# A change to a kernel

A Trainium2 kernel in Tile. Each change is traced through the code before it is run; then its result is given, and at the end why.

## The inputs

From the reference program:

~~~python
D_MODEL = 1024
BATCH = 1
SEQ = 512
DEPTH = 1
D_MIX = D_MODEL
D_RET = D_MIX // 2
D_POOL = D_MIX - D_RET
RET_HEADS = 8
RET_HEAD_DIM = D_RET // RET_HEADS
RET_CHUNK = 128
ROPE_BASE = 10000.0
POOL_WINDOWS = (2, 4, 8, 16)
POOL_GROUPS = len(POOL_WINDOWS)
POOL_GROUP_DIM = D_POOL // POOL_GROUPS
D_IN_PROJ = 4 * D_RET + D_POOL
N_EXPERTS = 32
TOP_K = 4
D_EXPERT = D_MODEL
SWIGLU_LIMIT = 7.0
SWIGLU_ALPHA = 1.702
PLE_DIM = 256
NORM_EPS = 1e-5
GN_EPS = 1e-5
CHUNK = 64
ROPE_THETA = 10000.0
RMS_EPS = 1e-6
NEG_INF = -1e30
A_HEADS = 8
A_HEAD_DIM = 64
A_WIDTH = A_HEADS * A_HEAD_DIM
IDX_HEADS = 8
IDX_DIM = 64
IDX_ROPE_DIM = 32
TOPK_MAX = 256
SPARSE_Q_BLOCK = 32
B_HEADS = 8
B_NOPE_DIM = 64
B_ROPE_DIM = 32
B_QK_DIM = B_NOPE_DIM + B_ROPE_DIM
B_V_DIM = 64
B_WIDTH = B_HEADS * B_V_DIM
Q_LORA = 384
KV_LORA = 256
DENSE_Q_BLOCK = 128
D_MIX_2 = A_WIDTH + B_WIDTH
_drawn_inputs = setup_inputs
def setup_inputs(seed=0):
    out = dict(first_inputs(seed))
    for name, value in second_inputs(seed + 1).items():
        if name != "x":
            out[name + "_2"] = value
    return out
def setup_inputs(seed=0):
    import zlib
    import numpy as np
    out = dict(_drawn_inputs(seed))
    spreads = {}
    factors = {'expert_b_gate_up': 5.548,
     'expert_b_down': 6.203,
     'norm_ple_w': 8.0,
     'norm_gain_2': 6.672,
     'a_q_norm_2': 8.0,
     'a_k_norm_2': 8.0,
     'b_q_latent_norm_2': 8.0,
     'b_kv_latent_norm_2': 8.0,
     'b_q_norm_2': 8.0,
     'b_k_norm_2': 8.0}
    for name, (base, spread) in spreads.items():
        noise = np.random.default_rng([zlib.crc32(name.encode()), seed]).standard_normal(out[name].shape)
        drawn = base * np.exp(spread * noise) if base else spread * noise
        out[name] = __import__('jax').numpy.asarray(drawn.astype(out[name].dtype))
    for name, factor in factors.items():
        out[name] = (out[name] * factor).astype(out[name].dtype)
    return out
~~~

## The kernel

This version passes the check below. Parts that the changes do not touch are left out, as marked.

~~~python
import math
from contextlib import ExitStack
import numpy as np
import concourse.bass as bass
import concourse.tile as tile
from concourse import mybir
F32 = mybir.dt.float32
F32R = mybir.dt.float32r
BF16 = mybir.dt.bfloat16
I32 = mybir.dt.int32
U32 = mybir.dt.uint32
AF = mybir.ActivationFunctionType
ALU = mybir.AluOpType
AX = mybir.AxisListType
S = 512
D = 1024
NE = 32
TOPK = 4
CAP = 96
FEW = 64
LESS = [i >= 2 and (i % 2 == 0 or i == 31) for i in range(NE)]
NT = 4
# ... lines 23 to 29 stand in the diff
DENSE = 2.0
DENSE_ON = 0.7
CHOSEN = 1.5
WARM = 10
GUESS, STEP = 2667363328, 1.58454729
ORDER = ((0, 2, 4, 6, 1, 3, 5, 7), (0, 2, 1, 3, 4, 6, 5, 7), (0, 1, 2, 3, 4, 5, 6, 7))
def const_tables():
    f32 = np.float32
    t = {}
    p = np.arange(128)
    t["ident"] = np.eye(128, dtype=f32)
    t["before"] = (p[:, None] < p[None, :]).astype(f32)
    t["ones"] = np.ones((128, 128), f32)
    t["iota"] = np.broadcast_to(p.astype(f32), (128, 128))
    inv = f32(10000.0) ** (-np.arange(32, dtype=f32) / f32(32))
# ... lines 45 to 51 stand in the diff
    t["key"] = np.broadcast_to((NE - 1 - e + np.where(e == 0, 2 ** 17, np.where(e == 1, 2 ** 16, 0))).astype(f32), (128, NE))
    ranks = np.zeros(NE, f32)
    ranks[[i for i in range(NE) if not LESS[i]] + [i for i in range(NE) if LESS[i]]] = np.arange(NE)
    t["ranks"] = np.broadcast_to(np.concatenate([ranks, ranks + NE]), (128, 2 * NE))
    t["second"] = (NE * (p[:, None] // NE)).astype(f32)
    t["caps"] = np.broadcast_to(np.where(LESS, FEW, CAP).astype(f32), (128, NE))
    lg = np.log1p(-np.power(2.0, -5.0 - np.arange(8)))
# ... lines 59 to 66 left out
    mq = np.zeros((128, NT, 4), f32)
# ... lines 68 to 72 left out
    late = ("ident", "hneg", "mq", "mk")
    cols, parts, o = {}, ([], []), [0, 0]
# ... lines 75 to 85 left out
    for gi, w in enumerate((2, 4, 8, 16)):
# ... lines 87 to 94 left out
    pos = np.arange(S, dtype=f32)
    tabs = []
    for d in (64, 32):
        half = d // 2
        fr = np.power(f32(10000.0), -np.arange(half, dtype=f32) * f32(2.0) / f32(d)).astype(f32)
        ang = (pos[:, None] * fr[None, :]).astype(f32).astype(np.float64)
        for f in (np.cos, np.sin):
# ... lines 102 to 107 stand in the diff
        self.n = 0
        self.fills = []
        self.ne = NE
    def name(self, s):
        self.n += 1
        return f"{s}_{self.n}"
    def next(self, ring):
        ring.append(ring.pop(0))
        return ring[-1]
    def wchunk(self, src, k, n, dst=None, **kw):
        return self.split(self.load(src, k, n), k, n, dst, **kw)
    def load(self, src, k, n, parts=1):
        raw = self.next(self.wr).tile([128, k, n], F32, tag="wr", name="wr")
# ... lines 121 to 123 left out
    def split(self, raw, k, n, dst=None, parts=1, after=None):
# ... lines 125 to 136 left out
    def mm3(self, out, a, b, first, last):
        mm = self.nc.tensor.matmul
        mm(out, a[0], b[0], start=first, stop=False)
        mm(out, a[1], b[0], start=False, stop=False)
        mm(out, a[0], b[1], start=False, stop=last)
# ... lines 142 to 146 left out
        nc.vector.tensor_single_scalar(i, w.bitcast(I32), 1, op=ALU.logical_shift_right)
# ... lines 148 to 167 left out
        self.nc.sync.dma_start(t, bass.AP(tensor=src.tensor, offset=src.offset, ap=[[0, 128], [1, n]]))
        return t
    def transpose4(self, src, i0=0, n=4, m=128, pool=None):
        ps = (pool or self.tr).tile([128, n, m], F32, tag="tr", name="tr")
        for j in range(n):
            self.nc.tensor.transpose(ps[:, j, :], src[0:m, (i0 + j) * 128:(i0 + j + 1) * 128], self.c["ident"][0:m, 0:m])
        return ps
# ... lines 175 to 178 left out
    def split_in(self, ps, dst, sl, which="hl"):
        dh, dl = dst
        if "h" in which:
            self.nc.scalar.activation(dh[:, :, sl], ps, AF.Copy)
        if "l" in which:
            self.nc.vector.tensor_tensor(out=dl[:, :, sl], in0=ps, in1=dh[:, :, sl].bitcast(F32), op=ALU.subtract)
# ... lines 185 to 190 left out
    def tok(self, t):
        return slice(t * 128, t * 128 + 128)
# ... lines 193 to 203 left out
        for pair in ((0, 1), (2, 3)):
            ps = {t: self.mm.tile([128, 512], F32, tag="mm", name="mm") for t in pair}
# ... lines 206 to 231 left out
    def drain(self, gen=None):
# ... lines 233 to 243 left out
        for half in res:
            ps = self.mm.tile([128, 512], F32, tag="mm", name="mm")
# ... lines 246 to 254 left out
    def rows(self, t):
        return [t[:, k, :] for k in range(t.shape[1])]
    def run(self):
        tc, nc, I = self.tc, self.nc, self.I
        with ExitStack() as g:
            self.con = g.enter_context(tc.tile_pool(name="con", bufs=1))
            self.dr = g.enter_context(tc.tile_pool(name="dr", bufs=1, space=bass.MemoryType.DRAM))
            self.h = self.con.tile([128, NT, D], F32, name="h")
            self.hn_d = self.dr.tile([S, D], F32, name="hn_d")
            self.y_d = self.dr.tile([S, D], F32, name="y_d")
            self.x2_d = self.dr.tile([S, D], F32, name="x2_d")
            wr = g.enter_context(tc.tile_pool(name="wr", bufs=2))
            wh = g.enter_context(tc.tile_pool(name="wh", bufs=2))
            with ExitStack() as a:
                wr2 = a.enter_context(tc.tile_pool(name="wr2", bufs=3))
                self.wr = [wr2, wr, wr2, wr, wr2]
                self.wh = [wh] * 2
                self.rp = a.enter_context(tc.tile_pool(name="rp", bufs=1))
                self.junk = self.rp.tile([128, D], BF16, name="junk")
                with ExitStack() as f:
# ... lines 275 to 282 stand in the diff
                self.back(f)
    def psum(self, f, name, mm, tr, **more):
        PS = bass.MemoryType.PSUM
        self.mm = f.enter_context(self.tc.tile_pool(name="mm" + name, bufs=mm, space=PS))
        self.tr = f.enter_context(self.tc.tile_pool(name="tr" + name, bufs=tr, space=PS))
    def angles(self, P):
        nc, I, c = self.nc, self.I, self.c
# ... lines 290 to 302 left out
        rem, parts = 2 * math.pi, []
        for _ in range(3):
# ... lines 305 to 321 left out
        h, half = x.shape[1], x.shape[3]
# ... lines 323 to 327 left out
    def front(self, f):
        tc, nc, I = self.tc, self.nc, self.I
        self.psum(f, "f", 4, 4)
        P = f.enter_context(tc.tile_pool(name="fs", bufs=1))
        B8 = f.enter_context(tc.tile_pool(name="f8", bufs=4))
        A = f.enter_context(tc.tile_pool(name="fp", bufs=1))
        T2 = f.enter_context(tc.tile_pool(name="f2", bufs=2))
# ... lines 335 to 338 left out
        ps = self.tr.tile([128, 512], F32, tag="tr", name="tr")
# ... lines 340 to 342 left out
        raw = {}
        xs = [T4.tile([128, D], F32, tag="t4", name="xt") for _ in range(NT)]
        gain = T4.tile([128, D], F32, tag="t4", name="g_mix")
        first, last = slice(0, 512), slice(512, D)
# ... lines 347 to 354 left out
        raw[0] = self.load(self.wsrc(w, 0, 4, 1024, 512), 4, 512, 2)
# ... lines 356 to 359 left out
        raw[4] = self.load(self.wsrc(w, 4, 4, 1024, 512), 4, 512, 2)
# ... lines 361 to 367 left out
        for half, ts in ((0, (0, 1)), (1, (0, 1)), (0, (2, 3)), (1, (2, 3))):
# ... lines 369 to 386 left out
        def rope(dst, is_k):
            def ep(t, ps):
# ... lines 389 to 393 left out
                tp = self.transpose4(flat)
# ... lines 395 to 403 left out
        self.linear(w, 1024, 512, acts, keep(v), raw=raw)
# ... lines 405 to 407 left out
        ys = []
        def retain():
            st = {}
            for n in range(1, NT):
                ps = self.tr.tile([128, 4, 128], F32, tag="tr", name="tr")
# ... lines 413 to 423 left out
            for n in range(NT):
                tl = self.tok(n)
                sc = T4.tile([128, 2, 4, 128], F32, tag="t4", name="sc")
                pss = [self.tr.tile([128, 4, 128], F32, tag="tr", name="tr") for _ in range(2)]
                for hp in range(4):
                    for par in range(2):
                        rows = slice(64 * par, 64 * par + 64)
# ... lines 431 to 434 left out
                yps = self.tr.tile([128, 8, 64], F32, tag="tr", name="tr")
# ... lines 436 to 467 left out
                ps = self.tr.tile([128, 4, 128], F32, tag="tr", name="tr")
# ... lines 469 to 481 left out
                ps = self.tr.tile([128, 512], F32, tag="tr", name="tr")
# ... lines 483 to 507 left out
        def turned(t, half):
            o = slice(512 * half, 512 * half + 512)
            yield
            ps = self.transpose4(self.h[:, t, :], 4 * half)
            nc.scalar.activation(hT[t][:, 4 * half:4 * half + 4, :], ps, AF.Copy)
            self.sumsq(self.h[:, t, o], s2[t][half])
            yield
            if half:
                nc.scalar.dma_start(self.y_d[self.tok(t), :], self.h[:, t, :])
                yield from self.router(t, hT[t], s2[t], hg[t], R)
# ... lines 518 to 533 left out
        nc, I, c, C = self.nc, self.I, self.c, self.rp
# ... lines 535 to 550 left out
    def router(self, t, hT, s2, hg, T):
# ... lines 552 to 559 left out
        lp = self.tr.tile([128, 512], F32, tag="tr", name="tr")
# ... lines 561 to 574 left out
        gs = T.tile([128, 1], F32, tag="gs", name="gs")
        nc.scalar.activation(ge, tv[:, 0:4], AF.Exp, bias=nm, accum_out=gs)
        nc.vector.reciprocal(gs, gs)
        nc.vector.tensor_scalar(ge, ge, gs, None, op0=ALU.mult)
# ... lines 579 to 588 left out
        pp = self.tr.tile([128, 512], F32, tag="tr", name="tr")
        for a in range(t + 1):
            nc.tensor.matmul(pp[:, 0:NE], bf["before" if a == t else "ones"], mask[:, a, :], start=(a == 0), stop=(a == t))
# ... lines 592 to 594 left out
    def tokens(self, cols, n):
        tok = self.c["tok"].rearrange("p (a t) -> p a t", a=2)
# ... lines 597 to 606 left out
    def slots(self, i0, n, T, late=None):
        for t3 in self.slots_by(i0, n, T, self.tr.tile([128, 512], F32, tag="tr", name="tr"), late):
            pass
        return t3
    def slots_by(self, i0, n, T, ps, late=None):
        nc, c = self.nc, self.c
        pre = "m" if late is None else "o"
        by, cols = (self.by_e, self.tcols0) if i0 == 0 and late is None else (self.by_i, self.tcols)
        for j in range(n):
            i = i0 + j
            for t in range(NT):
                at = by[:, t, 0, i:i + 1]
                oh = T.tile([128, 128], BF16, tag="oh", name="oh", bufs=10)
                if late is None:
                    k = 2 if LESS[i] else 1
                    row = self.bf["iota"][:, None, 0:128 // k].to_broadcast([128, k, 128 // k])
                    nc.vector.tensor_scalar(oh.rearrange("p (k m) -> p k m", k=k), row, at, None, op0=ALU.is_equal)
                else:
                    nc.vector.tensor_scalar(oh, c["iota"], float((FEW if LESS[i] else CAP) + CAP * late), at, op0=ALU.add, op1=ALU.is_equal)
                nc.tensor.matmul(ps[:, j * 5:j * 5 + 5], oh, cols[:, t, i, :], start=(t == 0), stop=(t == NT - 1))
            yield
        tb = T.tile([128, n, 5], F32, tag="tb", name="tb")
        nc.vector.tensor_copy(tb, ps[:, 0:n * 5].rearrange("p (e c) -> p e c", c=5))
        v = T.tile([128, n], F32, tag="sv", name="sv")
        z = T.tile([128, n], F32, tag="sz", name="sz")
        gi = T.tile([128, n], I32, tag=pre + "gi", name="gi")
        gt = T.tile([128, n], F32, tag=pre + "gt", name="gt")
        nc.vector.scalar_tensor_tensor(out=v, in0=tb[:, :, 0], scalar=16.0, in1=tb[:, :, 1], op0=ALU.mult, op1=ALU.add)
        nc.vector.tensor_scalar(z, v, 0.0, c["far"], op0=ALU.is_equal, op1=ALU.mult)
        nc.vector.scalar_tensor_tensor(out=v, in0=v, scalar=-1.0, in1=z, op0=ALU.add, op1=ALU.add)
        nc.vector.tensor_copy(gi, v)
        nc.vector.tensor_tensor(out=gt, in0=tb[:, :, 2], in1=tb[:, :, 3], op=ALU.add)
        nc.vector.tensor_tensor(out=gt, in0=gt, in1=tb[:, :, 4], op=ALU.add)
        yield gi, gt
    def arrange(self, P, T, sel):
        nc, c = self.nc, self.c
        cp = self.tr.tile([128, 512], F32, tag="tr", name="tr")
        for t in range(NT):
            nc.tensor.matmul(cp[:, 0:NE], self.bf["ones"], self.mask[:, t, :], start=(t == 0), stop=(t == NT - 1))
        key = P.tile([128, NE], F32, name="key")
        own = P.tile([128, NE], F32, name="own")
        rank = P.tile([128, 3], F32, name="rank")
        nc.vector.scalar_tensor_tensor(out=key, in0=cp[:, 0:NE], scalar=float(NE), in1=c["key"], op0=ALU.mult, op1=ALU.add)
        nc.vector.tensor_tensor(out=own, in0=key, in1=c["sel"], op=ALU.mult)
# ... lines 651 to 657 stand in the diff
        kp = self.tr.tile([128, 512], F32, tag="tr", name="tr")
        nc.tensor.matmul(kp[:, 0:NE], rank[0:NE, 0:1].to_broadcast([NE, 128]), perm[0:NE, 0:NE], start=True, stop=True)
        ki = P.tile([128, NE], I32, name="ki")
        nc.vector.tensor_copy(ki, kp[:, 0:NE])
        self.order = P.tile([128, NE], I32, name="order")
        nc.vector.tensor_scalar(self.order, ki, NE - 1, NE - 1, op0=ALU.bitwise_and, op1=ALU.bitwise_xor)
# ... lines 664 to 671 left out
        tp = self.tr.tile([128, 512], F32, tag="tr", name="tr")
        for t in range(NT):
            nc.tensor.transpose(tp[0:64, self.tok(t)], self.by_e[:, t].rearrange("p a e -> p (a e)"), c["ident"])
        bt = T.tile([128, S], F32, tag="ag", name="by_t")[0:64]
        nc.scalar.activation(bt, tp[0:64, :], AF.Copy)
        bp = self.tr.tile([128, NT, 2, NE], F32, tag="tr", name="tr")
        for t in range(NT):
            nc.tensor.matmul(bp[:, t].rearrange("p a e -> p (a e)"), bt[:, self.tok(t)], perm, start=True, stop=True)
        nc.vector.tensor_copy(self.by_i, bp)
        self.gates(self.by_i[:, :, 1], self.tcols, NE, T)
    def moe(self, f, Q):
        tc, nc, I, c = self.tc, self.nc, self.I, self.c
# ... lines 684 to 699 stand in the diff
        tabs = {}
        X = {}
# ... lines 702 to 746 stand in the diff
                for n in range(2):
                    bias(n, True)
            for c0 in range(0, 8, 2):
                w = raw.pop(0) if raw else self.load(src(c0 * 128, 256).rearrange("o (k p) n -> p (o k) n", p=128), 2, 1024)
                for kk in range(2):
                    k = c0 + kk
                    hi, lo = self.next(parts)
                    if raw:
                        nc.vector.tensor_copy(hi[:, 0:1], tabs[0][1])
                    nc.scalar.activation(hi, w[:, kk], AF.Copy)
                    nc.vector.tensor_tensor(out=lo, in0=w[:, kk], in1=hi.bitcast(F32), op=ALU.subtract)
                    if few:
                        for part in (hi, lo):
                            for n in range(2):
                                nc.tensor.matmul(ps[:, n, :], pair[2][:, k, :], part[:, n * 512:n * 512 + 512],
                                                 start=k == 0 and part is hi, stop=k == 7 and part is lo)
                                if bias is not None and k == 0 and part is hi:
                                    bias(n, False)
                    else:
                        for n in range(2):
# ... lines 767 to 773 stand in the diff
                    raw = T.tile([128, 1024], F32, tag="gs", name="raw")[:, 0:512]
                    both = T.tile([128, 2, 512], F32R, tag="gs", name="both")
                    hi, lo = both[:, 0], both[:, 1]
                    nc.sync.dma_start(raw, src(k * 128, 128, n * 512, 512))
                    nc.scalar.activation(hi, raw, AF.Copy)
                    nc.vector.tensor_tensor(out=lo, in0=raw, in1=hi.bitcast(F32), op=ALU.subtract)
                    self.mm3(ps[:, n, :], (pair[0][:, k, :], pair[1][:, k, :]), (hi, lo), first and k == 0, last and k == 7)
        wgu, wdn = I["expert_w_gate_up"][0], I["expert_w_down"][0]
        def glu(gt, up):
            def clamp(g, u):
                nc.vector.tensor_scalar(gt, g, 7.0, None, op0=ALU.min)
                nc.vector.tensor_scalar(up, u, 7.0, -7.0, op0=ALU.min, op1=ALU.max)
            return (clamp, lambda: nc.scalar.activation(gt, gt, AF.Gelu_apprx_sigmoid),
                    lambda: nc.vector.scalar_tensor_tensor(out=up, in0=up, scalar=1.0, in1=gt, op0=ALU.add, op1=ALU.mult))
        def clamped(ps, half, p):
# ... lines 789 to 814 stand in the diff
            y = ys[0:m, self.n % 2, :]
            nc.scalar.activation(y, ps.rearrange("p a n -> p (a n)"), AF.Copy, scale=gate[0:m])
            for o in range(0, m, m // n):
                nc.gpsimd.indirect_dma_start(out=self.y_d[:, :], out_offset=bass.IndirectOffsetOnAxis(ap=rows[0:m // n], axis=0),
                                             in_=y[o:o + m // n], in_offset=None, bounds_check=S - 1, oob_is_err=False,
                                             compute_op=ALU.add)
        at = {}
        def expert(e):
            if e < 2:
                return bass.ds(e, 1)
# ... lines 825 to 847 stand in the diff
            gt_d = self.dr.tile([rounds, CAP, NE], F32, name="gt_d")
            most = nc.values_load(self.beyond[0:1, NE:NE + 1], min_val=0, max_val=S)
            with tc.If(most > 0):
                for r in range(rounds):
                    for e0 in range(0, NE, 8):
                        gi, gt = self.slots(e0, 8, Q, r)
                        for d, a in ((gi_d, gi), (gt_d, gt)):
                            nc.sync.dma_start(d[r, :, e0:e0 + 8], a[0:CAP])
                with tc.For_i(0, NE, 1) as i:
                    here = nc.values_load(self.beyond[0:1, bass.ds(i, 1)], min_val=0, max_val=S)
                    es = bass.ds(nc.values_load(self.order[0:1, bass.ds(i, 1)], min_val=0, max_val=NE - 1), 1)
                    for r in range(rounds):
                        with tc.If(here > CAP * r):
                            gi = T.tile([CAP, 1], I32, tag="rgi", name="ogi")
                            gt = T.tile([CAP, 1], F32, tag="rgt", name="ogt")
                            for d, a in ((gi_d, gi), (gt_d, gt)):
                                nc.sync.dma_start(a, d[r, :, bass.ds(i, 1)])
                            x = T.tile([128, 1024], F32, tag="gs", name="ox")[0:CAP]
                            nc.gpsimd.memset(x, 0.0)
# ... lines 867 to 875 stand in the diff
                                pieces(lambda a, n, b, m: wgu[es, a:a + n, half * 1024 + b:half * 1024 + b + m].rearrange("o a n -> (o a) n"),
                                       ps, xp, True, True)
                                b = ys[0:CAP, 0, :]
                                row = I["expert_b_gate_up"][0, es, cols]
                                nc.sync.dma_start(b, row.to_broadcast([CAP, 1024]))
                                nc.vector.tensor_tensor(out=b, in0=ps.rearrange("p a n -> p (a n)"), in1=b, op=ALU.add)
                                now(clamped(b.rearrange("p (a n) -> p a n", a=2), half, ap))
                            ps = self.mm.tile([CAP, 2, 512], F32, tag="mm", name="mm")
# ... lines 884 to 948 stand in the diff
        self.psum(f, "b", 3, 1)
        self.st = f.enter_context(tc.tile_pool(name="stb", bufs=3, space=PS))
        self.po = f.enter_context(tc.tile_pool(name="po", bufs=1, space=PS))
        X = f.enter_context(tc.tile_pool(name="bx", bufs=1, reuse_waits="tile"))
        pt = X.tile([128, NT, 256], F32, tag="xh0", name="pt")
        nc.sync.dma_start(pt, I["p"][0, 0].rearrange("(t p) n -> p t n", p=128))
        wp = X.tile([128, 2, 1024], F32, tag="xl0", name="wp")
# ... lines 956 to 963 left out
    def embed(self, f, xd, acts, pt, wp, wph, php, s2):
        tc, nc, I, c, h = self.tc, self.nc, self.I, self.c, self.h
        B8 = f.enter_context(tc.tile_pool(name="e8", bufs=1, reuse_waits="tile"))
        T4 = f.enter_context(tc.tile_pool(name="e4", bufs=8, reuse_waits="tile"))
        T2 = f.enter_context(tc.tile_pool(name="e2", bufs=2, reuse_waits="tile"))
# ... lines 969 to 973 left out
        def projected(pp):
# ... lines 975 to 986 left out
            for k in range(2):
                nc.vector.tensor_tensor(out=lo[k], in0=wp[:, k, :], in1=wph[:, k, :].bitcast(F32), op=ALU.subtract)
            for t in range(NT):
                sl = self.tok(t)
                for n in range(2):
                    nn = slice(512 * n, 512 * n + 512)
                    ps = self.mm.tile([128, 512], F32, tag="mm", name="mm")
                    for k in range(2):
# ... lines 995 to 1006 stand in the diff
        def gated(t, halves=(0, 1)):
            ht = h[:, t, :]
            for half in halves:
                o = slice(512 * half, 512 * half + 512)
                ps, = self.by_tile(res[half:half + 1], acts, self.tok(t))
                sg = T2.tile([128, 512], F32, tag="sg", name="sg")
# ... lines 1013 to 1015 left out
        def normed(t):
            ht = h[:, t, :]
            xn = T2.tile([128, D], F32, tag="xn", name="xn")
            nc.vector.tensor_tensor(out=xn, in0=ht, in1=g2, op=ALU.mult)
            self.turn_in(xn, xd, t, pool=self.st)
            r3 = inverse(ht, 1e-5, "s3")
            nc.vector.scalar_tensor_tensor(out=ht, in0=ht, scalar=r3, in1=gf, op0=ALU.mult, op1=ALU.mult)
            nc.sync.dma_start(self.x2_d[self.tok(t), :], ht)
            r4 = inverse(ht, 1e-6, "s4")
# ... lines 1025 to 1043 stand in the diff
                gated(t, (half,))
                if half:
                    normed(t)
    def attention(self, f, X, acts, s2):
        tc, nc, I, c = self.tc, self.nc, self.I, self.c
        P = f.enter_context(tc.tile_pool(name="bp", bufs=1, reuse_waits="tile"))
        slots = [f.enter_context(tc.tile_pool(name=f"b8{i}", bufs=1, reuse_waits="tile")) for i in range(7)]
        T2 = f.enter_context(tc.tile_pool(name="b2", bufs=2, reuse_waits="tile"))
        def big(slot, shape, name, dt=F32):
# ... lines 1053 to 1091 left out
        def ep_qi(t, ps):
# ... lines 1093 to 1097 left out
            tp = self.transpose4(o.rearrange("p h d -> p (h d)"))
# ... lines 1099 to 1102 left out
        def latent(x, n, gain, dh, dl, t):
# ... lines 1104 to 1109 left out
            tp = self.transpose4(o, 0, n // 128)
            nc.scalar.activation(dh[:, :, self.tok(t)], tp, AF.Copy)
            nc.vector.tensor_tensor(out=dl[:, :, self.tok(t)], in0=tp, in1=dh[:, :, self.tok(t)].bitcast(F32), op=ALU.subtract)
        def ep_ki(t, ps):
# ... lines 1114 to 1119 left out
            tp = self.transpose4(o.rearrange("p a d -> p (a d)"), 0, 1)
# ... lines 1121 to 1132 left out
        def choose():
            for i in TURN[1:]:
                nk = 128 * (i + 1)
                sc = T2.tile([128, 512], F32, tag="isc", name="isc", bufs=1)
                for hd in range(8):
                    rows = slice(64 * (hd % 2), 64 * (hd % 2) + 64)
                    ps = self.st.tile([128, 512], F32, tag="tr", name="tr")
# ... lines 1140 to 1162 left out
        nc.vector.tensor_copy(idr, c["ident"])
        om = self.h
        def stream(tiles):
# ... lines 1166 to 1175 left out
                    scores[g] = ps = self.st.tile([128, 512], F32, tag="tr", name="tr")
# ... lines 1177 to 1179 left out
            for g, ((i, hs, _, v, vcol, out), grp, first, last) in enumerate(groups):
# ... lines 1181 to 1195 left out
                tp = self.transpose4(e, 0, nb, pool=self.st)
# ... lines 1197 to 1252 left out
        def ep_a(dst, tabs):
            def ep(t, ps):
# ... lines 1255 to 1265 left out
                tp = self.transpose4(o.rearrange("p h d -> p (h d)"))
                nc.scalar.activation(dst[:, :, self.tok(t)], tp, AF.Copy)
            return ep
        def sparse():
            def score(dst, hd, i, nk):
                rows = slice(64 * (hd % 2), 64 * (hd % 2) + 64)
# ... lines 1272 to 1296 left out
        first = dense(0, qb0, kb0)
# ... lines 1298 to 1300 left out
        self.drain(first)
# ... lines 1302 to 1335 left out
        ps = self.tr.tile([128, 4, 128], F32, tag="tr", name="tr")
        for hd in range(4):
            self.nc.tensor.transpose(ps[0:100, hd, :], o[:, hd, :], self.c["ident"])
# ... lines 1339 to 1348 left out
    tables, cols = const_tables()
# ... lines 1350 to 1358 left out
~~~

## The check

Each version is built for the chip and then run in the instruction-level simulator with its race detector on. The run must end, and the outputs must be finite and agree with the reference within bounds. A version can fail by a data race, a semaphore race, a deadlock, NaN or inf, wrong values, a read of memory that it has not written, or a refusal by the build. The simulator fills memory that was never written with NaN and refuses most reads of bytes that still belong to an earlier tile. Tile gives a tile its slot at its first write; tiles of one tag take their slots in the order in which the code first writes them, while other ready work may be reordered; a deadlock over slots is found when the kernel is built. The race detector takes semaphore waits and drains, with what follows from them, as order. Queue order serves between TensorE's matmuls and transposes, except in the row-tile case below; on another engine it does not order a compute instruction's write after an earlier compute instruction's read, whatever the distance. It also counts as data races, when nothing orders them, two engines on one PSUM bank and 32-partition quadrant, reads included; two matmuls from different row tiles of one tiling mode into one bank and quadrant; and two Pool instructions in which different Q7 cores both read or both write the same 16 partitions, the cores being counted from each operand's start partition. A wait on an engine's compute instruction covers its earlier compute instructions. Most reads of SBUF or PSUM bytes last written under another tensor's name are refused, padding included.

## Change 1, to the kernel above

~~~diff
--- before.py
+++ after.py
@@ -23,7 +23,8 @@
 FAR = 4096.0
 NEG = 2.0 ** 100
 SENT = 3.0e38
-BATCHES = {0: 2, 2: 2, 4: 4, 8: 8, 16: 8, 24: 8}
+BATCHES = {0: 2, 2: 2, **{i: 4 for i in range(4, NE, 4)}}
+ALONE, LAG = 24, 5
 TURN = (0, 1, 3, 2)
 CHOOSE = 1.3
 CHOOSE_ON = 1.0
@@ -45,7 +46,7 @@
     t["freq"] = np.broadcast_to(inv.astype(f32), (128, 32))
     t1 = p[:, None] + 128 * np.arange(NT)[None, :] + 1
     t["tok"] = np.stack([t1 // 16, t1 % 16], axis=1).astype(f32)
-    t["sel"] = ((p[:, None] % 32 == np.arange(32)[None, :]) & (p[:, None] < 64)).astype(f32)
+    t["sel"] = (p[:, None] % 32 == np.arange(32)[None, :]).astype(f32)
     t["far"] = (FAR + 1 + p[:, None]).astype(f32)
     t["fold"] = (p[:, None] % FEW == np.arange(FEW)[None, :]).astype(f32)
     e = np.arange(NE)
@@ -102,6 +103,11 @@
             tabs.append(f(ang).astype(f32).reshape(NT, 128, half).transpose(1, 0, 2).reshape(128, -1))
     rope2 = np.ascontiguousarray(np.concatenate(tabs, axis=1))
     return {"c_small": small, "c_lasting": lasting, "c_decay": decay, "c_band": band, "c_rope2": rope2}, cols
+class Part:
+    def __init__(self, part):
+        self.part = part
+    def tile(self, *a, **kw):
+        return self.part
 class Kern:
     def __init__(self, tc, I, out, cols):
         self.tc, self.nc, self.I, self.out, self.cols = tc, tc.nc, I, out, cols
@@ -275,8 +281,7 @@
                     self.front(f)
                 with ExitStack() as f:
                     Q = f.enter_context(tc.tile_pool(name="mq", bufs=2, reuse_waits="tile"))
-                    more = [f.enter_context(tc.tile_pool(name=f"wr4{i}", bufs=1, reuse_waits="tile")) for i in range(2)]
-                    self.wr = [wr, wr2, wr, wr2, wr2] + more
+                    self.wr = [wr, wr2, wr, wr2, wr2] + [Part(self.h[:, 2 * i:2 * i + 2, :]) for i in range(2)]
                     self.moe(f, Q)
                 self.wr, self.wh = [wr], [wh]
             with ExitStack() as f:
@@ -651,7 +656,9 @@
         nc.vector.tensor_reduce(out=rank[:, 0:1], in_=own, op=ALU.add, axis=AX.X)
         nc.vector.tensor_scalar(own, key, rank[:, 0:1], None, op0=ALU.is_gt)
         nc.vector.tensor_reduce(out=rank[:, 1:2], in_=own, op=ALU.add, axis=AX.X)
-        nc.vector.tensor_scalar(sel, c["ranks"][:, 0:NE], rank[:, 1:2], None, op0=ALU.is_equal)
+        for half in range(2):
+            q = slice(64 * half, 64 * half + 64)
+            nc.vector.tensor_scalar(sel[q, half], c["ranks"][q, 0:NE], rank[q, 1:2], None, op0=ALU.is_equal)
         nc.vector.tensor_tensor(out=rank[:, 2:3], in0=rank[:, 1:2], in1=c["second"], op=ALU.add)
         perm = P.tile([64, 2 * NE], F32, name="perm")
         nc.vector.tensor_scalar(perm, c["ranks"][0:64], rank[0:64, 2:3], None, op0=ALU.is_equal)
@@ -684,16 +691,16 @@
         self.psum(f, "m", 3, 2)
         P = f.enter_context(tc.tile_pool(name="mp", bufs=1))
         T = f.enter_context(tc.tile_pool(name="mt", bufs=2))
-        sel = P.tile([128, NE], F32R, name="sel")
+        sel = P.tile([128, 2, NE], F32R, name="sel")
+        nc.gpsimd.memset(sel.bitcast(F32), 0.0)
         self.by_i = P.tile([128, NT, 2, NE], F32, name="by_i")
         self.tcols = P.tile([128, NT, NE, 5], BF16, name="tcols")
         self.tokens(self.tcols, NE)
-        bt = P.tile([128, 2 * D], F32R, name="bt")
-        nc.gpsimd.memset(bt.bitcast(F32)[64:128, :], 0.0)
+        bt = P.tile([128, D], F32R, name="bt")
         ys = P.tile([128, 2, D], F32, name="ys")
-        braw = ys.rearrange("p a n -> p (a n)")
-        for r in (0, 32):
-            nc.scalar.dma_start(braw[r:r + 32, :], I["expert_b_gate_up"][0])
+        braw = ys[:, 0, :]
+        for r in range(0, 128, NE):
+            nc.scalar.dma_start(braw[r:r + NE], I["expert_b_gate_up"][0][:, r // 64 * D:r // 64 * D + D])
         xgs = [P.tile([CAP, D], F32, name=f"xg{i}") for i in range(2)]
         for x in xgs:
             nc.gpsimd.memset(x, 0.0)
@@ -702,45 +709,74 @@
         halves = [[self.wh[0].tile([128, 2, 1024], F32R, tag=tag, name=tag) for tag in ("wh", "wl")] for _ in range(2)]
         parts = [[a[:, i] for a in pair] for i in range(2) for pair in halves]
         parts += [[P.tile([128, 1024], F32R, name=f"w{k}{i}") for k in "hl"] for i in range(2)]
-        self.at_tile, self.late = 0, []
-        def later(stages):
-            self.late += [(self.at_tile + d, fn) for d, fn in stages]
-        def now(stages):
-            for _, fn in stages:
-                fn()
-        def next_tile(n=1):
-            self.at_tile += n
-            while due := [a for a in self.late if a[0] <= self.at_tile]:
-                a = min(due, key=lambda a: a[0])
-                self.late.remove(a)
-                a[1]()
+        self.at_tile, self.jobs, self.tr_used = 0, [], 0
+        def job(gen, wait=0):
+            j = [self.at_tile + wait, gen]
+            self.jobs.append(j)
+            return j
+        def step_job(j):
+            try:
+                j[0] += next(j[1])
+            except StopIteration:
+                self.jobs.remove(j)
+        def next_tile():
+            self.at_tile += 1
+            while due := [j for j in self.jobs if j[0] <= self.at_tile]:
+                step_job(due[0])
+        def finish(j):
+            while any(j is k for k in self.jobs):
+                before = self.tr_used
+                step_job(j)
+                if self.tr_used == before == 2 and (other := [k for k in self.jobs if k is not j]):
+                    step_job(other[0])
+        def bank():
+            while self.tr_used == 2:
+                yield 1
+            self.tr_used += 1
+            return self.tr.tile([128, 512], F32, tag="tr", name="tr")
+        def free():
+            self.tr_used -= 1
+        def now(gen):
+            for _ in gen:
+                pass
         def tables(e, t3):
             for j in range(BATCHES[e]):
                 tabs[e + j] = [a[:, j:j + 1] for a in t3]
         def table(e):
-            ps = self.mm.tile([128, 2, 512], F32, tag="mm", name="mm")
-            gen = self.slots_by(e, BATCHES[e], Q, ps[:, 0, :])
-            later([(j, lambda: next(gen)) for j in range(BATCHES[e])] + [(BATCHES[e] + 2, lambda: tables(e, next(gen)))])
+            ps = yield from bank()
+            gen = self.slots_by(e, BATCHES[e], Q, ps)
+            for _ in range(BATCHES[e]):
+                next(gen)
+                yield 1
+            yield LAG
+            tables(e, next(gen))
+            free()
         def gather(e):
             m = FEW if LESS[e] else CAP
-            nc.gpsimd.indirect_dma_start(out=xgs[e % 2][0:m], out_offset=None, in_=self.hn_d[:, :],
+            nc.gpsimd.indirect_dma_start(out=xgs[LESS[e]][0:m], out_offset=None, in_=self.hn_d[:, :],
                                          in_offset=bass.IndirectOffsetOnAxis(ap=tabs[e][0][0:m], axis=0),
                                          bounds_check=S - 1, oob_is_err=False)
         def pair(m, tag):
-            t = T.tile([128, 8, 2 * m], F32R, tag=tag, name=tag)
+            t = T.tile([128, 8, 2 * m], F32R, tag=f"{tag}{m}", name=tag)
             return t[:, :, 0:m], t[:, :, m:2 * m], t
-        def turned(x, m):
-            p = pair(m, "x2")
-            tp = {}
-            def begin(j):
-                tp[j] = self.transpose4(x, 4 * j, m=m)
-            def end(j, which):
-                self.split_in(tp[j], [a[:, 4 * j:4 * j + 4] for a in p[0:2]], slice(0, m), which)
-            return p, [(1, lambda: begin(0)), (6, lambda: end(0, "h")), (7, lambda: end(0, "l")),
-                       (8, lambda: begin(1)), (13, lambda: end(1, "h")), (14, lambda: end(1, "l"))]
-        def turn(e):
-            X[e], stages = turned(xgs[e % 2], FEW if LESS[e] else CAP)
-            return stages
+        def turned(x, m, p):
+            for j in range(2):
+                ps = (yield from bank())[:, 0:4 * m].rearrange("p (n m) -> p n m", n=4)
+                for i in range(4):
+                    nc.tensor.transpose(ps[:, i, :], x[0:m, (4 * j + i) * 128:(4 * j + i + 1) * 128], c["ident"][0:m, 0:m])
+                yield LAG
+                for which in "hl":
+                    self.split_in(ps, [a[:, 4 * j:4 * j + 4] for a in p[0:2]], slice(0, m), which)
+                    yield 1
+                free()
+        def fetch(e, wait):
+            while e not in tabs:
+                yield 1
+            gather(e)
+            yield wait
+            m = FEW if LESS[e] else CAP
+            X[e] = pair(m, "x")
+            yield from turned(xgs[LESS[e]], m, X[e])
         A = {}
         def chunks(src, ps, pair, raw=(), bias=None, few=False):
             if bias is not None and not few:
@@ -767,7 +803,7 @@
                             nn = slice(n * 512, n * 512 + 512)
                             self.mm3(ps[:, n, :], (pair[0][:, k, :], pair[1][:, k, :]), (hi[:, nn], lo[:, nn]),
                                      bias is None and k == 0, k == 7)
-                    next_tile()
+                    yield k
         def pieces(src, ps, pair, first, last):
             for k in range(8):
                 for n in range(2):
@@ -789,26 +825,41 @@
             gu = ps.rearrange("p a (m s) -> p (a m) s", s=2)
             gt, up = (T.tile([CAP, 512], F32, tag=tag, name=tag) for tag in ("ag", "au"))
             clamp, gelu, mul = glu(gt, up)
-            tp = []
-            def end(which):
-                self.split_in(tp[0], [a[:, 4 * half:4 * half + 4] for a in p[0:2]], slice(0, CAP), which)
-            return [(3, lambda: clamp(gu[:, :, 0], gu[:, :, 1])), (5, gelu), (6, mul),
-                    (6, lambda: tp.append(self.transpose4(up, m=CAP))), (11, lambda: end("h")), (12, lambda: end("l"))]
+            clamp(gu[:, :, 0], gu[:, :, 1])
+            yield 2
+            gelu()
+            yield 1
+            mul()
+            tp = (yield from bank())[:, 0:4 * CAP].rearrange("p (n m) -> p n m", n=4)
+            for i in range(4):
+                nc.tensor.transpose(tp[:, i, :], up[:, i * 128:(i + 1) * 128], c["ident"][0:CAP, 0:CAP])
+            yield LAG
+            for which in "hl":
+                self.split_in(tp, [a[:, 4 * half:4 * half + 4] for a in p[0:2]], slice(0, CAP), which)
+                yield 1
+            free()
         def folded(ps, half, p):
             gs = T.tile([128, 2, 512], F32, tag="gs", name="gs")
+            nc.scalar.activation(gs, ps, AF.Copy)
+            yield 1
             v = gs.rearrange("p a (m s) -> p (a m) s", s=2)
+            tp = (yield from bank()).rearrange("p (n m) -> p n m", n=8)
+            for s in range(2):
+                for b in range(4):
+                    nc.tensor.matmul(tp[:, 4 * s + b, :], v[:, b * 128:b * 128 + 128, s], c["fold"], start=True, stop=True)
+            yield LAG
             gt, up = (T.tile([128, 4, FEW], F32, tag=tag, name=tag) for tag in ("ag", "au"))
             clamp, gelu, mul = glu(gt, up)
-            tp = []
-            def fold():
-                tp.append(self.tr.tile([128, 8, FEW], F32, tag="tr", name="tr"))
-                for s in range(2):
-                    for b in range(4):
-                        nc.tensor.matmul(tp[0][:, 4 * s + b, :], v[:, b * 128:b * 128 + 128, s], c["fold"], start=True, stop=True)
-            def end(which):
+            clamp(tp[:, 0:4], tp[:, 4:8])
+            free()
+            yield 1
+            gelu()
+            yield 1
+            mul()
+            yield 1
+            for which in "hl":
                 self.split_in(up, [a[:, 4 * half:4 * half + 4] for a in p[0:2]], slice(0, FEW), which)
-            return [(4, lambda: nc.scalar.activation(gs, ps, AF.Copy)), (5, fold), (8, lambda: clamp(tp[0][:, 0:4], tp[0][:, 4:8])),
-                    (9, gelu), (10, mul), (11, lambda: end("h")), (12, lambda: end("l"))]
+                yield 1
         def scatter(ps, gate, rows, n=1):
             self.n += 1
             m = ps.shape[0]
@@ -825,23 +876,33 @@
             if e not in at:
                 at[e] = nc.values_load(self.order[0:1, e:e + 1], engines=[mybir.EngineType.SP], min_val=0, max_val=NE - 1)
             return bass.ds(at[e], 1)
-        def gate_up(e, half, raw=()):
-            m = 128 if LESS[e] else CAP
-            ps = self.mm.tile([m, 2, 512], F32, tag="mm", name="mm")
+        J = {}
+        def gate_up(e, half):
+            few = LESS[e]
+            finish(J[e, "x"])
+            ps = self.mm.tile([128 if few else CAP, 2, 512], F32, tag="mm", name="mm")
             def bias(n, first):
-                r = FEW if LESS[e] else CAP
-                nc.tensor.matmul(ps[0:r, n, :], sel[:, e:e + 1].to_broadcast([128, r]),
-                                 bt[:, half * 1024 + n * 512:half * 1024 + n * 512 + 512], start=first, stop=False)
+                r = FEW if few else CAP
+                nc.tensor.matmul(ps[0:r, n, :], sel[:, half, e:e + 1].to_broadcast([128, r]),
+                                 bt[:, n * 512:n * 512 + 512], start=first, stop=False)
             ex = expert(e)
-            chunks(lambda r, n: wgu[ex, r:r + n, half * 1024:half * 1024 + 1024], ps, X[e], raw, bias, LESS[e])
+            yield from chunks(lambda r, n: wgu[ex, r:r + n, half * 1024:half * 1024 + 1024], ps, X[e], () if few else raws, bias, few)
             if half == 0:
-                A[e] = pair(FEW if LESS[e] else CAP, "a2")
-            later((folded if LESS[e] else clamped)(ps, half, A[e]))
+                A[e] = pair(FEW if few else CAP, "a")
+            J[e, half] = job((folded if few else clamped)(ps, half, A[e]), LAG)
         def down(e):
-            ps = self.mm.tile([128 if LESS[e] else CAP, 2, 512], F32, tag="mm", name="mm")
+            few = LESS[e]
+            finish(J[e, 0])
+            ps = self.mm.tile([128 if few else CAP, 2, 512], F32, tag="mm", name="mm")
             ex = expert(e)
-            chunks(lambda r, n: wdn[ex, r:r + n, :], ps, A[e], few=LESS[e])
-            later([(4, lambda: scatter(ps, tabs[e][1], tabs[e][0], 2 if LESS[e] else 1))])
+            for k in chunks(lambda r, n: wdn[ex, r:r + n, :], ps, A[e], few=few):
+                yield
+                if k == 3:
+                    finish(J[e, 1])
+            def out():
+                scatter(ps, tabs[e][1], tabs[e][0], 2 if few else 1)
+                yield 0
+            job(out(), LAG)
         def overflow():
             rounds = -(-(S - FEW) // CAP)
             gi_d = self.dr.tile([rounds, CAP, NE], I32, name="gi_d")
@@ -867,9 +928,9 @@
                             nc.gpsimd.indirect_dma_start(out=x, out_offset=None, in_=self.hn_d[:, :],
                                                          in_offset=bass.IndirectOffsetOnAxis(ap=gi[:, 0:1], axis=0),
                                                          bounds_check=S - 1, oob_is_err=False)
-                            xp, stages = turned(x, CAP)
-                            now(stages)
-                            ap = pair(CAP, "a2")
+                            xp = pair(CAP, "x")
+                            now(turned(x, CAP, xp))
+                            ap = pair(CAP, "a")
                             for half in range(2):
                                 ps = self.mm.tile([CAP, 2, 512], F32, tag="mm", name="mm")
                                 cols = slice(half * 1024, half * 1024 + 1024)
@@ -884,65 +945,85 @@
                             pieces(lambda a, n, b, m: wdn[es, a:a + n, b:b + m].rearrange("o a n -> (o a) n"), ps, ap, True, True)
                             scatter(ps, gt, gi)
         def gated_bias():
-            bd = T.tile([128, D], F32, tag="gs", name="bd")
+            bd = T.tile([128, D], F32, tag="yb", name="bd", bufs=1)
             for r in range(0, 128, NE):
                 nc.sync.dma_start(bd[r:r + NE], I["expert_b_down"][0])
-            gT = P.tile([128, S], F32R, name="gT")
             bs = P.tile([128, D], F32R, name="bs")
-            tp = self.tr.tile([128, 512], F32, tag="tr", name="tr")
+            yield 8
+            nc.scalar.activation(bs, bd, AF.Copy)
+            nc.vector.tensor_tensor(out=bs[64:128], in0=bd[64:128], in1=bs[64:128].bitcast(F32), op=ALU.subtract)
+            rows = P.tile([128, NT], I32, name="rows")
             for t in range(NT):
-                g4 = T.tile([128, 4, NE], F32, tag="g4", name="g4")
+                g4 = T.tile([128, 4, NE], F32, tag="g4", name="g4", bufs=1)
                 nc.vector.tensor_copy(g4, self.G[:, t, None, :].to_broadcast([128, 4, NE]))
-                nc.tensor.transpose(tp[:, self.tok(t)], g4.rearrange("p a e -> p (a e)"), c["ident"])
-            def parts():
-                nc.scalar.activation(gT, tp, AF.Copy)
+                nc.vector.tensor_scalar(rows[:, t:t + 1], c["far"], 128.0 * t - FAR - 1, None, op0=ALU.add)
+                yield 1
+                tp = yield from bank()
+                nc.tensor.transpose(tp[:, 0:128], g4.rearrange("p a e -> p (a e)"), c["ident"])
+                yield LAG
+                gT = T.tile([128, 128], F32R, tag="gT", name="gT", bufs=1)
+                nc.scalar.activation(gT, tp[:, 0:128], AF.Copy)
+                yield 1
                 for r in (32, 96):
                     q = slice(r, r + NE)
-                    nc.vector.tensor_tensor(out=gT[q], in0=tp[q], in1=gT[q].bitcast(F32), op=ALU.subtract)
-                nc.scalar.activation(bs, bd, AF.Copy)
-                nc.vector.tensor_tensor(out=bs[64:128], in0=bd[64:128], in1=bs[64:128].bitcast(F32), op=ALU.subtract)
-            def products(t):
-                ps = self.mm.tile([128, 2, 512], F32, tag="mm", name="mm")
+                    nc.vector.tensor_tensor(out=gT[q], in0=tp[q, 0:128], in1=gT[q].bitcast(F32), op=ALU.subtract)
+                free()
+                yield 1
+                y = T.tile([128, D], F32, tag="yb", name="yb", bufs=1)
                 for n in range(2):
-                    nc.tensor.matmul(ps[:, n, :], gT[:, self.tok(t)], bs[:, n * 512:n * 512 + 512], start=True, stop=True)
-                later([(3, lambda: nc.scalar.activation(self.h[:, t, :], ps.rearrange("p a n -> p (a n)"), AF.Copy))])
-            later([(5, parts)] + [(6 + 8 * t, lambda t=t: products(t)) for t in range(NT)])
+                    ps = yield from bank()
+                    nc.tensor.matmul(ps, gT, bs[:, n * 512:n * 512 + 512], start=True, stop=True)
+                    yield LAG
+                    nc.scalar.activation(y[:, n * 512:n * 512 + 512], ps, AF.Copy)
+                    free()
+                nc.gpsimd.indirect_dma_start(out=self.y_d[:, :], out_offset=bass.IndirectOffsetOnAxis(ap=rows[:, t:t + 1], axis=0),
+                                             in_=y, in_offset=None, bounds_check=S - 1, oob_is_err=False, compute_op=ALU.add)
+                yield 8
         ne = self.ne
         self.gates(self.G[:, :, 0:2], self.tcols0, 2, T)
         tables(0, self.slots(0, BATCHES[0], Q))
         gather(0)
-        nc.vector.tensor_copy(bt[0:64, 0:1], tabs[0][1][0:64])
-        nc.scalar.activation(bt[0:64, :], braw[0:64, :], AF.Copy)
-        nc.vector.tensor_tensor(out=bt[32:64, :], in0=braw[32:64, :], in1=bt[32:64, :].bitcast(F32), op=ALU.subtract)
-        gather(1)
+        nc.vector.tensor_copy(bt[:, 0:1], tabs[0][1])
+        nc.scalar.activation(bt, braw, AF.Copy)
+        for r in (32, 96):
+            q = slice(r, r + NE)
+            nc.vector.tensor_tensor(out=bt[q], in0=braw[q], in1=bt[q].bitcast(F32), op=ALU.subtract)
         self.arrange(P, T, sel)
         def early(i, dst):
             nc.sync.dma_start(dst, self.wsrc(wgu[i // 8], 2 * (i % 4), 2, 1024 * (i // 4 % 2), 1024))
             return dst
         raws = [early(i, self.next(self.wr).tile([128, 2, 1024], F32, tag="wr", name="wr")) for i in range(7)]
-        raws += [early(7 + i, self.h[:, 2 * i:2 * i + 2, :]) for i in range(2)]
         overflow()
-        raws.append(early(9, ys))
-        now(turn(0))
-        for e in range(ne):
-            if e == 0:
-                table(2)
-                later(turn(1))
-            gate_up(e, 0, raws)
-            if e + 2 < ne:
-                gather(e + 2)
-            if 0 < e < ne - 1:
-                later(turn(e + 1))
-            if 0 < e < ne - 1:
-                down(e - 1)
-            if e + 3 in BATCHES:
-                table(e + 3)
-            gate_up(e, 1, raws)
-            if e == min(10, ne - 1):
-                gated_bias()
-        for e in (ne - 2, ne - 1):
-            down(e)
-        next_tile(8)
+        raws.append(early(7, ys))
+        def stream(es):
+            for e, after in zip(es, es[1:] + [None]):
+                at = es.index(e)
+                if after is not None:
+                    J[after, "x"] = job(fetch(after, 16))
+                if not LESS[e] and 4 * (at // 2) + 4 in BATCHES and at % 2 == 0:
+                    job(table(4 * (at // 2) + 4))
+                if e == 11:
+                    job(gated_bias())
+                yield from gate_up(e, 0)
+                if at and after is not None:
+                    yield from down(es[at - 1])
+                yield from gate_up(e, 1)
+            for e in es[-2:]:
+                yield from down(e)
+        X[0] = pair(CAP, "x")
+        now(turned(xgs[0], CAP, X[0]))
+        J[0, "x"] = None
+        job(table(2))
+        J[2, "x"] = job(fetch(2, 6))
+        many, few = (stream([i for i in range(ne) if LESS[i] == k]) for k in (False, True))
+        for _ in many:
+            next_tile()
+            if self.at_tile >= ALONE and next(few, 0) != 0:
+                next_tile()
+        for _ in few:
+            next_tile()
+        while self.jobs:
+            next_tile()
     def back(self, f):
         tc, nc, I, c = self.tc, self.nc, self.I, self.c
         PS = bass.MemoryType.PSUM
@@ -995,12 +1076,10 @@
                         self.mm3(ps, (ph[:, k, sl], pl[:, k, sl]), (wph[:, k, nn], lo[k][:, nn]), k == 0, k == 1)
                     self.evac(pp[:, t, nn], ps)
         def routed(t):
+            nc.sync.dma_start(h[:, t, :], self.y_d[self.tok(t), :])
+        def gather(t):
+            ht = h[:, t, :]
             y = T4.tile([128, D], F32, tag="t4", name="y")
-            nc.sync.dma_start(y, self.y_d[self.tok(t), :])
-            return y
-        def gather(t, y):
-            ht = h[:, t, :]
-            nc.vector.tensor_tensor(out=ht, in0=ht, in1=y, op=ALU.add)
             nc.vector.tensor_tensor(out=y, in0=ht, in1=gp, op=ALU.mult)
             self.turn_in(y, xd, t, pool=self.st)
             rs[t] = inverse(ht, 1e-5, "ss")
@@ -1025,19 +1104,20 @@
             nc.vector.tensor_tensor(out=s2[:, t:t + 1], in0=r3, in1=r4, op=ALU.mult)
         rs = {}
         pp = B8.tile([128, NT, D], F32, name="pp")
-        first = routed(0)
+        for t in range(NT):
+            routed(t)
         gp = self.bcast_row(B8, I["norm_ple_w"], D, "g_ple")
         projected(pp)
-        gather(0, first)
+        gather(0)
         own = [(B8.tile([128, 4, 512], F32R, name=f"plh{i}"), B8.tile([128, 4, 512], F32R, name=f"pll{i}")) for i in range(2)]
         res = self.resident(I["ple_gate_w"][0], [None, None] + own, parts=2, after=php[:, 1, 1, S - 1:S].bitcast(F32))
-        gather(1, routed(1))
+        gather(1)
         gf = self.bcast_row(B8, I["final_norm_w"], D, "g_fin")
         g2 = self.bcast_row(B8, I["norm_gain_2"], D, "g_2")
         nc.vector.tensor_tensor(out=g2, in0=g2, in1=gf, op=ALU.mult)
         for t in range(2):
             gated(t)
-            gather(t + 2, routed(t + 2))
+            gather(t + 2)
             normed(t)
         for half in range(2):
             for t in (2, 3):
~~~

### Trace

1. Hunks in order.
 - Constants: `BATCHES` becomes 0:2, 2:2, then 4:4, 8:4 … 28:4; `ALONE, LAG = 24, 5` is new.
 - `t["sel"]` covers 128 partitions.
 - `Part` hands out halves of `self.h` in the `wr` ring in place of two pools.
 - `arrange`: `sel[q, half]` is written for partitions 0-63 and 64-127.
 - `moe` set-up: `sel` [128,2,32], `bt` [128,1024], `braw` in `ys[:, 0]`.
 - Scheduling: generator jobs, `bank()`/`free()` on the two `tr` banks, `finish`.
 - `pair` tags become `x96`, `x64`, `a96`, `a64`; `xgs` goes by `LESS[e]`.
 - `chunks` yields `k`; `clamped`, `folded`, `gate_up`, `down` are generators.
 - `gated_bias` adds into `y_d` instead of writing `self.h`.
 - Driver: stream many (0,1,3,5,…,29) and stream few (2,4,…,30,31), interleaved.
 - `back`: `routed` loads `h` from `y_d`.

2. Bias layout. The `braw` loads take r = 0, 32 from columns 0-1023 and r = 64, 96 from columns 1024-2047. `bt` then holds high parts on 0-31 and 64-95, and low parts on 32-63 and 96-127. `sel` is zeroed by the memset, then `sel[0:64, 0]` and `sel[64:128, 1]` are filled, so `sel[:, half, e:e + 1]` picks high plus low of the right half. Both SBUF inputs of each subtract start in the same quadrant, which is what the Trainium skill's VectorE page asks for. This closes.

3. Early weights. Seven tiles come from the ring (wr 2, wr2 3, two halves of `h`) and one is `ys`: i = 0..7 cover expert 0, both halves, four pairs each. `chunks` pops four per `gate_up(0, …)`, so the list is empty after expert 0. `h` was stored to `y_d` in the front by `nc.scalar.dma_start(self.y_d[self.tok(t), :], self.h[:, t, :])`, and `back` reloads it before any use there. Tracked accesses of one tile order these. This closes.

4. Gated bias. `rows` is `far + 128t - 4097` = p + 128t, unique within each DMA. The accumulate is issued from gpsimd, the issuer that the skill's DMA page requires for accumulation. No fault is seen.

5. Can `finish` spin in Python? `fetch(1, 16)` gathers at tile 1 and takes a bank at tile 16. At the resume, `finish(J[1, "x"])` finds `fetch(2)` holding the other bank and first in `other`. Both step through their splits and second transposes, then `fetch(1)` ends. `table(2)` ends near tile 8 and `table(4)` near tile 10 in the code, so `while e not in tabs` ends for 2 and 4. No endless loop appears here. `next(few, 0) != 0` is false at `k == 0` too, which only skips one tick.

6. The two `tr` banks. `bank()` admits two holders in code order, so each third tile comes after a `free()` whose readers are already written. This closes.

7. The `mm` tag has three slots. Where both streams switch together, a fourth tile is first written in code up to five ticks before the oldest one's clamp or copy. That reader needs only its own `ps`, and `parts` has six entries, so by itself this is a stall. What follows is that `mm` tiles are bound in code order.

8. The table tiles. `gi` and `gt` carry tags `mgi` and `mgt` in `Q`, with `bufs=2`. Their first three users are batch 0 (experts 0, 1), batch 2 (experts 2, 3) and batch 4 (experts 4-7). `tables` keeps slices of each: `a[:, j:j + 1]`. The accessors of batch 0's tile include expert 1's `scatter(ps, tabs[e][1], tabs[e][0], …)`. Batch 4 therefore needs `scatter(1)`, or both `scatter(2)` and `scatter(3)`, to finish before `tensor_copy(gi, v)` can take a slot. Is everything those scatters need free of batch 4?

9. Hand count of the streams. Many yields:
 - expert 0: 1-8 and 9-16, with no down because `at` is 0.
 - expert 1: `gate_up(1,0)` 17-24, `down(0)` 25-32, `gate_up(1,1)` 33-40.
 - expert 3: `gate_up(3,0)` 41-48, `down(1)` 49-56, `gate_up(3,1)` 57-64.

 Few starts once `self.at_tile >= ALONE`, after many yield 24, so few yield f follows many yield 23 + f:
 - expert 2: 1-8, 9-16.
 - expert 4: `gate_up(4,0)` 17-24, `down(2)` 25-32.

 Few yield 17 follows many yield 40. The code thus first writes the `mm` tile of `gate_up(4,0)` before that of `gate_up(3,0)`, and well before that of `down(1)` at many yield 49.

10. What does that first write wait for? For a few expert, the first matmul into `ps` is `nc.tensor.matmul(ps[:, n, :], pair[2][:, k, :], …)`, with the bias after it. `pair[2]` is `X[4]`, split from transposes of `xgs[1]`, which `gather(4)` fills through `tabs[4][0]`. That is batch 4's `gi`.

11. The chain closes on itself. Batch 4's `gi` waits for batch 0's slot; that waits for `scatter(1)`; that reads the `mm` tile of `down(1)`; that tile may be first written only after the `mm` tile of `gate_up(4,0)`; that needs `X[4]`, `gather(4)` and batch 4's `gi`. The alternative slot is no escape: `scatter(2)` needs `down(2)`, few yield 25, whose tile also follows `gate_up(4,0)`, and `scatter(3)` is later still.

12. Could reordering save it? Other ready work may move, and `gather(4)` may fall behind the scatters, but tiles of one tag are first written in code order, so the tile of `down(1)` cannot pass that of `gate_up(4,0)`. In the old single stream, `gate_up(4,0)` came after `down(1)` and `down(2)`, since `down(e - 1)` ran within expert e. Batch 4 waited for `scatter(1)` without a ring. The interleaving makes the ring, with the two-slot tag unchanged.

13. Weighing. The bias layout, early weights, gated bias and `tr` accounting hold as printed. The ring through the two `mgi` slots and the `mm` order depends on no timing, so it is met while the kernel is built, before any value is computed. The forecast is a deadlock over slots, with batch 4's table waiting on expert 1's scatter.

Verdict before the run: it deadlocks (chance of passing: 7 in 100).

### Result

The version deadlocked.

~~~text
DeadlockException: Deadlock detected!
Tile g4_10158 (needed by I-10159, InstTensorCopy from kernel.py::958) is waiting for a slot of tag 'g4' (without tag= or offset=, a tile's tag is its name) of pool 'mt' (bufs=1); all of that tag's slots are held by g4_9667.
Tile gt_6727 (needed by I-6732, InstTensorTensor from kernel.py::643) is waiting for a slot of tag 'mgt' of pool 'mq' (bufs=2); all of that tag's slots are held by gt_1937, gt_6690.
Tile gi_6726 (needed by I-6731, InstTensorCopy from kernel.py::642) is waiting for a slot of tag 'mgi' of pool 'mq' (bufs=2); all of that tag's slots are held by gi_1936, gi_6689.
Tile oh_7357 (needed by I-7358, InstTensorScalarPtr from kernel.py::628) is waiting for a slot of tag 'oh' (without tag= or offset=, a tile's tag is its name) of pool 'mq' (bufs=10); all of that tag's slots are held by oh_7321, oh_7324, oh_7327, oh_7330, oh_7333, oh_7336, oh_7339, oh_7342, oh_7351, oh_7354.
Tile wr_7540 (needed by I-7541, InstDMACopy from kernel.py::128) is waiting for a slot of tag 'wr' (without tag= or offset=, a tile's tag is its name) of pool 'wr2' (bufs=3); all of that tag's slots are held by wr_7383, wr_7431, wr_7440.
Tile wr_7569 (needed by I-7570, InstDMACopy from kernel.py::128) is waiting for a slot of tag 'wr' (without tag= or offset=, a tile's tag is its name) of pool 'wr' (bufs=2); all of that tag's slots are held by wr_7391, wr_7522.
If the tiles on a line above must be live at the same time, raise bufs= for their tag or give some of them another tag.
  line 1435, in kernel: with tile.TileContext(nc) as tc:
~~~

## Trying a fix

Steps 8 to 11 found it: gi_6726 and gt_6727 are batch 4's tables, held off by batches 0 and 2 (gi_1936, gi_6689; gt_1937, gt_6690). The g4, oh and wr lines likely follow. The patch gives each batch slots free of older scatters.

~~~diff
--- before.py
+++ after.py
@@ -635,6 +635,7 @@
         v = T.tile([128, n], F32, tag="sv", name="sv")
         z = T.tile([128, n], F32, tag="sz", name="sz")
-        gi = T.tile([128, n], I32, tag=pre + "gi", name="gi")
-        gt = T.tile([128, n], F32, tag=pre + "gt", name="gt")
+        held = len(BATCHES) if late is None else 2
+        gi = T.tile([128, n], I32, tag=pre + "gi", name="gi", bufs=held)
+        gt = T.tile([128, n], F32, tag=pre + "gt", name="gt", bufs=held)
         nc.vector.scalar_tensor_tensor(out=v, in0=tb[:, :, 0], scalar=16.0, in1=tb[:, :, 1], op0=ALU.mult, op1=ALU.add)
         nc.vector.tensor_scalar(z, v, 0.0, c["far"], op0=ALU.is_equal, op1=ALU.mult)
~~~

Nine batches get nine slots per tag, so no table waits for a scatter and the ring opens. Fourteen more small slots, about 448 bytes per partition if padded to 32, should fit. The fourth live `mm` tile still waits for a reader printed later, but that reader needs only earlier work: a `gs` slot, `ag`/`au` slots or `ys`. A hidden race or wrong value in the interleaved streams remains the main risk. Chance of passing: 73 in 100.

The patched version passed the check.

The run confirms that separate slots for the nine batches open the ring and that the unchanged `mm` and `tr` tags build and pass beside them; it was not made on a chip. The patch cures the fault for the check and keeps the interleaving. It takes fourteen more small slots.

## Why change 1 failed

The stated rule on first writes decides it: a tile that waits for a slot is safe only if some holder's last reader can run without it. Here those readers, the scatters, lay behind the first write of the `mm` tile of `gate_up(4, 0)`, which needed the waiting table. Before the change, `down(1)` and `down(2)` preceded `gate_up(4, 0)`, so a slot came free.

On a chip. The build stops while the instructions are being ordered, so no program exists and nothing reaches a chip.

The trace in hindsight. The forecast was right, and steps 8 to 11 decided it. Recounted, few yield 17 does follow many yield 40, and few yield 25 follows many yield 48, before many yield 49. The deadlock settled the open question of step 8. The patched version's pass then bears out step 6 and the stall of step 7: neither the two `tr` banks nor the fourth `mm` tile makes a ring of its own once the tables have slots. Step 7 is wrong that the reader needs only its own `ps`: `clamp` also needs slots of `ag` and `au`, the copy in `folded` a slot of `gs`, and the copy in `scatter` a half of `ys`. It also bears out the data claims of steps 2 to 4, which the first build could not test. Step 5 fits both runs, as tracing reached the scheduler.

To carry over. When the code order changes, as when one serial loop becomes interleaved streams, recount for every shared tag how many tiles stay live up to their last reader, and check whether that reader lies, by the data it needs or by the first-write order of any tag, behind work that needs the waiting tile.
